# A change to a kernel

A Trainium2 kernel in Tile. Each change is traced through the code before it is run; then its result is given, and at the end why.

## The inputs

From the reference program:

~~~python
D_MODEL = 1024
BATCH = 1
SEQ = 2048
DEPTH = 1
MLSTM_HEADS = 4
MLSTM_HEAD_DIM = 128
MLSTM_WIDTH = MLSTM_HEADS * MLSTM_HEAD_DIM
MLSTM_CHUNK = 128
N_GATES = 4 * MLSTM_HEADS
MLA_HEADS = 4
QK_NOPE = 128
QK_ROPE = 64
V_HEAD = 128
Q_LORA = 256
KV_LORA = 128
MLA_WIDTH = MLA_HEADS * V_HEAD
Q_BLOCK = 128
ROPE_THETA = 10000.0
D_MIX = MLSTM_WIDTH + MLA_WIDTH
OFF_Q = 0
OFF_K = OFF_Q + MLSTM_WIDTH
OFF_V = OFF_K + MLSTM_WIDTH
OFF_O = OFF_V + MLSTM_WIDTH
OFF_G = OFF_O + MLSTM_WIDTH
OFF_CQ = OFF_G + N_GATES
OFF_CKV = OFF_CQ + Q_LORA
OFF_KR = OFF_CKV + KV_LORA
IN_COLS = OFF_KR + QK_ROPE
D_FF = 2816
CONV_WIDTH = 3
PLE_DIM = 256
EPS = 1e-6
kernel_name = 'hybrid_mlstm_mla_convffn_block'
_drawn_inputs = setup_inputs
def setup_inputs(seed: int = 0) -> dict:
    key = jax.random.key(seed)
    ks = jax.random.split(key, 24)
    f32 = jnp.float32
    def nrm(k, shape, scale):
        return jax.random.normal(k, shape, f32) * scale
    def gain(k, shape):
        return 1.0 + 0.02 * jax.random.normal(k, shape, f32)
    gate_i = nrm(ks[4], (DEPTH, 2, MLSTM_HEADS), 0.1)
    gate_f = jnp.linspace(3.0, 6.0, MLSTM_HEADS, dtype=f32) + nrm(ks[5], (DEPTH, 2, MLSTM_HEADS), 0.1)
    b_gates = jnp.stack([gate_i, gate_f], axis=2).reshape(DEPTH, N_GATES)
    return {
        'x': nrm(ks[0], (BATCH, SEQ, D_MODEL), 1.0),
        'p': nrm(ks[1], (DEPTH, BATCH, SEQ, PLE_DIM), 1.0),
        'ln_mix_g': gain(ks[2], (DEPTH, D_MODEL)),
        'w_in': nrm(ks[3], (DEPTH, D_MODEL, IN_COLS), D_MODEL ** -0.5),
        'b_gates': b_gates,
        'conv_qk_w': nrm(ks[6], (DEPTH, CONV_WIDTH, 2 * MLSTM_WIDTH), CONV_WIDTH ** -0.5),
        'conv_qk_b': nrm(ks[7], (DEPTH, 2 * MLSTM_WIDTH), 0.02),
        'mlstm_norm_g': gain(ks[8], (DEPTH, MLSTM_WIDTH)),
        'q_norm_g': gain(ks[9], (DEPTH, Q_LORA)),
        'w_uq': nrm(ks[10], (DEPTH, Q_LORA, MLA_HEADS * (QK_NOPE + QK_ROPE)), Q_LORA ** -0.5),
        'kv_norm_g': gain(ks[11], (DEPTH, KV_LORA)),
        'w_ukv': nrm(ks[12], (DEPTH, KV_LORA, MLA_HEADS * (QK_NOPE + V_HEAD)), KV_LORA ** -0.5),
        'w_out': nrm(ks[13], (DEPTH, D_MIX, D_MODEL), D_MIX ** -0.5),
        'ln_ffn_g': gain(ks[14], (DEPTH, D_MODEL)),
        'w_up': nrm(ks[15], (DEPTH, D_MODEL, 2 * D_FF), D_MODEL ** -0.5),
        'conv_ffn_w': nrm(ks[16], (DEPTH, CONV_WIDTH, 2 * D_FF), CONV_WIDTH ** -0.5),
        'conv_ffn_b': nrm(ks[17], (DEPTH, 2 * D_FF), 0.02),
        'w_down': nrm(ks[18], (DEPTH, D_FF, D_MODEL), D_FF ** -0.5),
        'ple_norm_g': gain(ks[19], (DEPTH, D_MODEL)),
        'w_ple_gate': nrm(ks[20], (DEPTH, D_MODEL, D_MODEL), D_MODEL ** -0.5),
        'w_ple_proj': nrm(ks[21], (DEPTH, PLE_DIM, D_MODEL), PLE_DIM ** -0.5),
        'ple_post_g': gain(ks[22], (DEPTH, D_MODEL)),
        'final_g': gain(ks[23], (D_MODEL,)),
    }
def setup_inputs(seed=0):
    import zlib
    import numpy as np
    out = dict(_drawn_inputs(seed))
    spreads = {}
    factors = {'ln_mix_g': 4.211,
     'conv_qk_b': 64.0,
     'mlstm_norm_g': 31.963,
     'q_norm_g': 8.0,
     'kv_norm_g': 8.0,
     'ln_ffn_g': 4.344,
     'conv_ffn_b': 4.432,
     'ple_norm_g': 64.0,
     'ple_post_g': 56.512,
     'final_g': 8.462}
    for name, (base, spread) in spreads.items():
        noise = np.random.default_rng([zlib.crc32(name.encode()), seed]).standard_normal(out[name].shape)
        drawn = base * np.exp(spread * noise) if base else spread * noise
        out[name] = __import__('jax').numpy.asarray(drawn.astype(out[name].dtype))
    for name, factor in factors.items():
        out[name] = (out[name] * factor).astype(out[name].dtype)
    return out
~~~

## The kernel

This version passes the check below. Parts that the changes do not touch are left out, as marked.

~~~python
from contextlib import ExitStack
import itertools
from itertools import chain
import concourse.bass as bass
import concourse.tile as tile
from concourse import mybir
from concourse.masks import make_identity
from concourse._compat import with_exitstack
F32 = mybir.dt.float32
F32R = mybir.dt.float32r
BF16 = mybir.dt.bfloat16
AF = mybir.ActivationFunctionType
ALU = mybir.AluOpType
AX = mybir.AxisListType
PSUM = bass.MemoryType.PSUM
DRAM = bass.MemoryType.DRAM
P = 128
S = 2048
D = 1024
KT = D // P
NT = S // P
NH = 4
# ... lines 23 to 28 left out
DFF = 2816
NC2 = DFF // P
PLE = 256
EPS = 1e-6
SB = 512
# ... lines 34 to 38 left out
    for _ in range(n):
# ... lines 40 to 42 left out
def _rot(kind, idx):
    idx = list(idx)
    i = 0
    while True:
        yield f"{kind}{idx[i % len(idx)]}"
        i += 1
class Block:
    def __init__(self, ctx, tc, d):
        self.ctx, self.tc, self.nc, self.d = ctx, tc, tc.nc, d
        nc = self.nc
        self.px = ctx.enter_context(tc.tile_pool(name="px", bufs=1))
        self.pw = ctx.enter_context(tc.tile_pool(name="pw", bufs=1))
        self.cst = ctx.enter_context(tc.tile_pool(name="cst", bufs=1))
        self.sm1 = ctx.enter_context(tc.tile_pool(name="sm1", bufs=1))
        self.smp = ctx.enter_context(tc.tile_pool(name="smp", bufs=12))
        self.place = ctx.enter_context(tc.tile_pool(name="place", bufs=1))
        self.dram = ctx.enter_context(tc.tile_pool(name="dram", bufs=1, space=DRAM))
        self.ident = self.cst.tile([P, P], F32, name="ident")
        make_identity(nc, self.ident)
        self.nhalf = self.cst.tile([P, 8], F32, name="nhalf")
        nc.vector.memset(self.nhalf, -0.5)
        self.gt = self.cst.tile([P, 16, 16], F32, name="gt")
        dt = self.dram.tile
        self.qk_d = dt([NT, P, 8, P], F32, name="qk_d")
        self.v_d = dt([NT, P, 512], F32, name="v_d")
        self.o_d = dt([NT, P, 512], F32, name="o_d")
        self.rest_d = dt([P, 4, S], F32, name="rest_d")
        self.q_d = dt([NH, 8, P, 2, 256], F32, name="q_d")
        self.vv_d = dt([P, NT, P], F32, name="vv_d")
        self.ri_d = dt([NT, NH, P], F32, name="ri_d")
        self.wo_d = dt([NH, P, D], F32, name="wo_d")
        self.cb_d = dt([NT, P, NH, 129], F32, name="cb_d")
        self.kn_d = dt([NT, P, NH, P], F32, name="kn_d")
        self.row_d = dt([P, 2, P], F32, name="row_d")
        self.r_d = dt([S], F32, name="r_d")
        self.y_d = dt([NT, P, 8, P], F32, name="y_d")
# ... lines 79 to 88 stand in the diff
    def stat(self, n, name):
        t = self.smp.tile([P, 1 if n == 1 else 8], F32, name=name, tag="c1" if n == 1 else "c8")
        return t[:, 0:n]
    def split(self, src, hi, lo, act=True, sub=None):
        nc = self.nc
        if act:
            nc.scalar.copy(hi, src)
        else:
            nc.vector.tensor_copy(hi, src)
        (sub or nc.vector).tensor_tensor(lo, src, _f(hi), op=ALU.subtract)
    def split_g(self, src, g, hi, lo):
        nc = self.nc
        nc.scalar.activation(hi, src, AF.Copy, scale=g)
        nc.vector.scalar_tensor_tensor(lo, src, g, _f(hi), op0=ALU.mult, op1=ALU.subtract)
    def mm3(self, out, lh, ll, rh, rl, first, last, more=False):
        mm = lambda *a, **k: self.nc.tensor.matmul(*a, **k, skip_group_check=more)
# ... lines 105 to 115 stand in the diff
        self.nc.sync.dma_start(tile_, ap.unsqueeze(0).broadcast_to([P, n]))
        return tile_
    def run(self, out):
        def pools(es, side, *names):
            for n, b in names:
                setattr(self, "p" + n, es.enter_context(self.tc.tile_pool(
                    name=n, bufs=b, space=PSUM, side=side, reuse_waits="tile")))
# ... lines 123 to 135 left out
    def two(self, shape=None, name="fp"):
        self.nf = getattr(self, "nf", -1) + 1
        pool, tag = ((self.pfa, "fa"), (self.pfb, "fb"))[self.nf % 2]
        return pool.tile(shape or [P, D], F32, name=name, tag=tag)
    def bank(self, shape=None, name="bk"):
# ... lines 141 to 143 left out
    def in_proj(self):
# ... lines 145 to 147 left out
        wrot, rrot, trot, srot = _rot("w", (*range(9), 13)), _rot("w", range(9, 13)), _rot("t", range(4)), _rot("s", range(3))
        w_in = d["w_in"][0].rearrange("(a b p) c -> a p b c", b=2, p=P)
        def load_w(c0, n, before=None):
            out, raws = [], []
            def load(k2, parts=1):
                raw = self.at(next(rrot), [P, 2, 512], name="wraw")
                for i in range(parts):
                    bs = slice(2 * i // parts, 2 * (i + 1) // parts)
                    nc.sync.dma_start(raw[:, bs, :n], w_in[k2, :, bs, c0:c0 + n])
                raws.append(raw)
                return raw
            if before:
                load(0, 2)
                before(0)
                load(1, 2)
                before(1)
                load(2)
                load(3)
            for k2 in range(KT // 2):
                if k2 == len(raws):
                    load(k2)
                raw = raws[k2]
                for b in range(2):
                    w = self.at(next(wrot), [P, 2, 512], F32R, "wsp")
                    self.split_g(raw[:, b, :n], gcol[:, 2 * k2 + b:2 * k2 + b + 1], w[:, 0, :n], w[:, 1, :n])
                    out.append(w)
            return out
# ... lines 175 to 187 left out
        def ssq_x(st, x_t):
            sq = self.at("w13", [P, KT, P], name="x_sq")
# ... lines 190 to 203 left out
        def rest(st):
# ... lines 205 to 213 left out
            cos, sin, tt = sc[:, 0], sc[:, 1], sc[:, 2:6]
            nn = self.at(f"t{2 + st % 3}", [P, 512], name="nn")
            ssq = self.stat(2, "ssq2")
# ... lines 217 to 246 left out
        def first(f):
            fs = slice(4 * f, 4 * f + 4)
# ... lines 249 to 252 left out
        for st in range(NT + LAG_X):
# ... lines 254 to 271 left out
        for st in range(NT):
# ... lines 273 to 282 left out
        for st in range(NT):
# ... lines 284 to 289 left out
        for _ in gates:
# ... lines 291 to 299 left out
        side = chain(self.absorb(), self.q_up())
        urot, wrot = _rot("u", (0, 1, 2)), _rot("w", (6, 9, 10, 11))
        def load_qk(j):
# ... lines 303 to 305 left out
            for f in range(2):
                w = self.at(next(wrot), [P, 4, 2, P], F32R, "wqk")
                for k in range(4):
                    kt = 4 * f + k
# ... lines 310 to 406 left out
        raws = []
# ... lines 408 to 417 left out
        raw = self.at(place, [P, 1024], name="kvr")
# ... lines 419 to 443 left out
        for kt in range(2):
# ... lines 445 to 451 left out
        raw = load(0)
        yield from pause(5)
        for kt in range(2):
# ... lines 455 to 478 left out
        for kt in range(2):
# ... lines 480 to 487 left out
        raw = load(0)
        for _ in range(3):
# ... lines 490 to 542 left out
        gt = self.gt.rearrange("p (r f h) c -> p r f h c", r=2, f=2)
# ... lines 544 to 547 left out
        slots = iter([m[:, i] for m in mem for i in range(m.shape[1])])
# ... lines 549 to 574 left out
        pt = pbank()
# ... lines 576 to 598 left out
        pt = self.pml.tile([P, 2, 16], F32, name="gps", tag="ml")
        nc.tensor.matmul(pt, sel, mg, start=True, stop=True)
# ... lines 601 to 608 left out
        pt = self.pml.tile([P, 16], F32, name="gps", tag="ml")
# ... lines 610 to 613 left out
        pt = pbank()
# ... lines 615 to 621 left out
        nc.scalar.activation(em, em, AF.Exp, scale=-1.0)
# ... lines 623 to 639 left out
        pt = pbank()
# ... lines 641 to 781 left out
    def attend_begin(self):
# ... lines 783 to 790 left out
        def split_q(h, pr):
            q = qv[h, pr]
            qs = self.at("u2" if (h, pr) != (0, 0) else "w2", [P, 2, 256], F32R, "q_s")
# ... lines 794 to 797 left out
        def score_bank(s, kb):
            h, qt = s.h, s.qt
            qh, ql, qr = [t[:, (qt % 2) * P:(qt % 2) * P + P] for t in qv[h, qt // 2]]
            ks = slice(kb * 512, (kb + 1) * 512)
# ... lines 802 to 819 left out
        def expo(s, kb):
            if kb % 2 == 0:
                s.pe = self.at(next(prot), [P, 2, 512], name="pe")
            nc.scalar.activation(s.pe[:, kb % 2], s.banks[kb], AF.Exp, bias=s.nm, scale=ASCALE,
                                 accum_out=s.rs[:, kb:kb + 1])
# ... lines 825 to 829 left out
        self.steps = load_q, split_q, score_bank, start, soft, expo
# ... lines 831 to 834 left out
        self.first = cur = start(0, 0)
# ... lines 836 to 844 left out
    def attend(self, side):
# ... lines 846 to 860 left out
        def pv(w, half):
            h, pr, pts = w.h, w.pr, w.pts
# ... lines 863 to 865 left out
            for kb in (2 * half, 2 * half + 1):
                for j in range(4):
                    kt = kb * 4 + j
                    ks = slice(kt * P, (kt + 1) * P)
# ... lines 870 to 894 left out
        for i, (h, qt) in enumerate(seq):
# ... lines 896 to 906 left out
            if nxt is None:
                self.ps0 = self.pml.tile([P, 512], F32, name="wo0", tag="ml")
# ... lines 909 to 933 left out
        for _ in side:
            pass
    def norm_load(self, h, g, ssq_junk):
        nc = self.nc
        ssq = self.stat(1, "nt_s")
        nc.scalar.activation(ssq_junk, h, AF.Square, accum_out=ssq)
        r = self.rsq(ssq, 1, 1.0 / D)
        nc.vector.scalar_tensor_tensor(h, h, r, g, op0=ALU.mult, op1=ALU.mult)
    def transpose_out(self, xn, otag, dst, two=True):
# ... lines 943 to 949 left out
        for f in range(2):
            for j in range(4):
                kt = f * 4 + j
# ... lines 953 to 957 left out
        raw = self.at(("w13", "w13", "w13", "w13", "w13", "w12", "u2", "w0")[k], [P, D], name="wor")
# ... lines 959 to 982 left out
    def out_proj(self):
# ... lines 984 to 991 left out
        g2 = self.row_bcast(self.at("w10", [P, D], name="g2"), d["ln_ffn_g"][0], D)
        prev = None
        self.orot = _rot("t", range(6))
        sums = self.sums(0)
        for c in range(NT):
# ... lines 997 to 1006 left out
            if c == 14:
                self.up_prep(0)
                self.up_load(1)
            for hf in range(2):
                fs = slice(hf * 512, (hf + 1) * 512)
                begun = c == 0 and hf == 0
                ps = self.ps0 if begun else self.bank()
                self.out_mm(ps, y, range(4 if begun else 0, KT), fs)
                nc.vector.tensor_tensor(xt[:, fs], xt[:, fs], ps, op=ALU.add)
            nc.sync.dma_start(self.h1_d[c], xt)
            self.norm_load(xt, g2, self.at(f"t{6 + c % 2}", [P, D], BF16, "junk"))
            if prev is not None:
                self.transpose_out(*prev, two=False)
            prev = (xt, "w11", self.x2_d[:, :, c * P:(c + 1) * P])
            y, xt = nxt
        self.pending = prev
    def load_taps(self):
        d = self.d
        self.cw = []
        for a in range(4):
            cw = self.at(f"t{a}", [2 * NC2, P], name="fcwr")
            src = d["conv_ffn_w"][0, a] if a < 3 else d["conv_ffn_b"][0]
            self.nc.sync.dma_start(cw, src.rearrange("(j p) -> j p", p=P))
            self.cw.append(cw)
    def ffn_taps(self):
        nc = self.nc
        nct = 2 * NC2
        self.taps = self.cst.tile([P, 4, nct], F32, name="fcw")
        self.edge = self.cst.tile([P, nct, 2], F32, name="edge")
        for a, cw in enumerate(self.cw):
            pc = self.tbank([P, nct])
            nc.tensor.transpose(pc, cw, self.ident[:nct, :nct])
            nc.vector.tensor_copy(self.taps[:, a, :], pc)
    OPX = {"B11": (8, 9), "T1": (12, 13), "T2": (14, 15), "B21": (0, 1), "T3": (2, 3), "T4": (4, 5), "B22": (6, 7)}
# ... lines 1041 to 1047 stand in the diff
        t0 = b * 2 * SB
        ops = {} if b else {n: self.op_places(0, n) for n in ("B11", "T1", "T2")}
        if not b:
            self.xop = ops
        for k in range(4):
            src = lambda i: self.x2_d[:, k + i // 2 * 4, t0 + i % 2 * SB:t0 + i % 2 * SB + SB]
            yield from self.sum4(src, lambda i: self.t_d[b, i, :, k], {n: t[k] for n, t in ops.items()})
    def wsums(self, g):
# ... lines 1056 to 1061 stand in the diff
    def sum4(self, src, dst, ops):
        nc = self.nc
        r = []
        for i in range(4):
            r.append(self.at(f"t{i}", [P, SB], name="tsum"))
            nc.sync.dma_start(r[i], src(i))
        b11, b12, b21, b22 = r
        t1 = b12
        tt = nc.vector.tensor_tensor
        if ops:
            self.split(b11, *ops["B11"])
        else:
            yield
            t1 = self.at(self.p1tag, [P, SB], name="tsum1")
        tt(t1, b12, b11, op=ALU.subtract)
        tt(b22, b22, t1, op=ALU.subtract)
        tt(b11, b22, b11, op=ALU.subtract)
        tt(b21, b21, b22, op=ALU.subtract)
        if ops:
            self.split(b12, *ops["T1"])
            self.split(b22, *ops["T2"])
        for i, t in enumerate((t1, b22, b11, b21)):
            if not ops or i > 1:
                nc.sync.dma_start(dst(i), t)
        yield
    def op_places(self, blk, n):
        kk = self.BLOCKS[blk][2]
        out = []
        self.units = getattr(self, "units", {})
        for k in range(kk):
            x = self.OPX[n][k // 2] if kk == 4 else self.OPX3[n][k]
            key = blk, x
            if key not in self.units:
                self.units[key] = [self.at(f"x{x}", [P, 2, 2, SB], F32R, "op"), 0]
            t, e = self.units[key]
            self.units[key][1] += 1
            out.append((t[:, e, 0], t[:, e, 1]))
        return out
    def load_op(self, blk, n):
        ops = self.xop[n] = self.op_places(blk, n)
# ... lines 1102 to 1107 stand in the diff
                    src = self.t_d[blk, int(n[1]) - 1, :, k]
                else:
                    o = blk * 2 * SB + (int(n[2]) - 1) * SB
                    src = self.x2_d[:, (int(n[1]) - 1) * 4 + k, o:o + SB]
# ... lines 1112 to 1120 stand in the diff
            return self.down_load(i)
        b, c = divmod(i, NC2)
        w = lambda half, k0, k1: self.d["w_up"][0, k0 * P:k1 * P, (half * NC2 + c) * P:(half * NC2 + c + 1) * P].rearrange(
            "(k p) c -> p k c", p=P)
        tags = ("w12", "w13", "w0", "w1")
        self.raw = getattr(self, "raw", {})
        if b == 0:
            g, v = [self.at(t, [P, KT, P], name="fwr") for t in tags[i % 2 * 2:i % 2 * 2 + 2]]
            nc.sync.dma_start(g, w(0, 0, KT))
            nc.sync.dma_start(v, w(1, 0, KT))
            self.raw[i] = g, v
            return
        g = self.at(tags[0], [P, KT, P], name="fwr")
        nc.sync.dma_start(g, w(0, 0, KT))
        v = self.at(tags[1], [P, 4, P], name="fwr")
        nc.sync.dma_start(v, w(1, 4, KT))
        sv, sg = [self.at(t, [P, D], name="fws") for t in tags[2:]]
        nc.sync.dma_start(sv, self.s_d[c, 0])
        nc.sync.dma_start(sg, self.s_d[c, 1])
        self.raw[i] = g, v, sv, sg
    def down_load(self, i):
        nc = self.nc
        g, pr = divmod(i - self.NUP, 8)
        n = 2 * self.BLOCKS[2 + g][2]
        tags = ("w12", "w13", "w0", "w1")[i % 2 * 2:i % 2 * 2 + 2]
        raw = []
        for e, tag in enumerate(tags):
            t = self.at(tag, [P, n, P], name="hraw")
            o = (2 * pr + e) * P
# ... lines 1150 to 1154 left out
        self.raw[i] = raw
    def down_out(self, i, which=(0, 1)):
        g, pr = divmod(i - self.NUP, 8)
# ... lines 1158 to 1163 left out
    def up_pair(self, src):
# ... lines 1165 to 1167 left out
        if len(tags) == 1:
            t = self.at(tags[0], [P, 2, n], F32R, "fw2")
            hi, lo = t[:, 0], t[:, 1]
        else:
            hi, lo = [self.at(t, [P, n], F32R, "fw1") for t in tags]
        self.split(src, hi, lo)
        return [(hi[:, o:o + n // 2], lo[:, o:o + n // 2]) for o in (0, n // 2)]
    def up_prep(self, i):
        nc = self.nc
        b, c = divmod(i, NC2) if i < self.NUP else (0, None)
        flat = lambda t: t.rearrange("p k c -> p (k c)")
        raw = self.raw.pop(i)
        ops = {}
        g = flat(raw[0])
        ops["A11"], ops["A12"] = self.up_pair(g)
        n = g.shape[1]
        a22 = flat(raw[1]) if b else flat(raw[1])[:, n // 2:]
        d = self.at(("w2", "w10")[i % 2], [P, 2, n // 2], F32R, "fwd")
        self.split(a22, d[:, 0], d[:, 1])
        ops["A22"] = d[:, 0], d[:, 1]
        if b:
            sv, sg = raw[2:]
        else:
            sv, sg = flat(raw[1]), g
            lo, hi = slice(0, n // 2), slice(n // 2, n)
            tt = nc.vector.tensor_tensor
            tt(sv[:, hi], sv[:, lo], sv[:, hi], op=ALU.add)
            tt(sv[:, lo], g[:, lo], sv[:, lo], op=ALU.subtract)
        ops["S3"], ops["S1"] = self.up_pair(sv)
        keep = c is not None and not b
        if keep:
            nc.sync.dma_start(self.s_d[c, 0], sv)
        if not b:
            tt(sg[:, lo], sv[:, hi], sg[:, lo], op=ALU.subtract)
            tt(sg[:, hi], sg[:, hi], sg[:, lo], op=ALU.subtract)
        ops["S2"], ops["S4"] = self.up_pair(sg)
        if keep:
            nc.sync.dma_start(self.s_d[c, 1], sg)
        self.ops = getattr(self, "ops", {})
        self.ops[i] = ops
    def up_down(self, out):
        nc = self.nc
        taps, edge = self.taps, self.edge
        tt = nc.vector.tensor_tensor
        add = lambda o, a, b: tt(o, a, b, op=ALU.add)
        L, H = slice(0, SB), slice(SB, 2 * SB)
        NUP, blocks = self.NUP, self.BLOCKS
        self.hrot = _rot("", ("u0", "u2", "u1", "w11", "w7"))
        class Pair:
            pass
        def prod(out, w, x, more=False):
            wh, wl = w
            ops = self.xop[x]
            first, last = not more, len(ops) - 1
            for a, lo in ((wh, 0), (wl, 0), (wh, 1)):
                for k, parts in enumerate(ops):
                    nc.tensor.matmul(out, a[:, k * P:(k + 1) * P], parts[lo], start=first,
                                     stop=lo == 1 and k == last, skip_group_check=more)
                    first = False
        def rest_y(s):
            prod(s.y, s.ops["A22"], "T4", True)
# ... lines 1229 to 1234 stand in the diff
                add(s.uv[:, 2:2 + SB], s.p1, s.y)
        def rest_z(s):
            prod(s.z, s.ops["S4"], "B22", True)
# ... lines 1238 to 1243 stand in the diff
            b, c = divmod(s.i, NC2)
            u = s.uv if half else s.ug
            ct = half * NC2 + c
            if b:
                nc.vector.tensor_copy(u[:, 0:2], edge[:, ct])
            else:
                nc.vector.memset(u[:, 0:2], 0.0)
            t = self.at(("w7", "w11")[half], [P, 2 * SB], name="fgv")
            nc.scalar.activation(t, u[:, 0:2 * SB], AF.Identity, bias=taps[:, 3, ct:ct + 1], scale=taps[:, 0, ct:ct + 1])
            for tap in (1, 2):
                nc.vector.scalar_tensor_tensor(t, u[:, tap:tap + 2 * SB], taps[:, tap, ct:ct + 1], t,
                                               op0=ALU.mult, op1=ALU.add)
            nc.scalar.copy(edge[:, ct], u[:, 2 * SB:2 * SB + 2])
# ... lines 1257 to 1260 left out
            tt(t, s.val, t, op=ALU.mult)
            if b:
                nc.sync.dma_start(self.hid_d[c, :, 2 * SB - 1:4 * SB - 1], t)
            else:
                nc.sync.dma_start(self.hid_d[c, :, 0:2 * SB - 1], t[:, 1:])
            if s.i < NUP - 1:
                return
            nct = 2 * NC2
            e = self.cst.tile([P, 2, nct], F32, name="elast")
            self.hl = self.cst.tile([P, NC2], F32, name="hlast")
            tt(e[:, 0], edge[:, :, 0], taps[:, 0], op=ALU.mult)
            tt(e[:, 1], edge[:, :, 1], taps[:, 1], op=ALU.mult)
            tt(e[:, 0], e[:, 0], taps[:, 3], op=ALU.add)
            tt(e[:, 0], e[:, 0], e[:, 1], op=ALU.add)
            nc.scalar.activation(e[:, 1, 0:NC2], e[:, 0, 0:NC2], AF.Silu)
            tt(self.hl, e[:, 1, 0:NC2], e[:, 0, NC2:nct], op=ALU.mult)
        def turn(s, f):
            xn, otag, dst = self.pending
            if f == 0:
                self.pend_o = self.at(otag, [P, KT, P], name="nt_o")
            pt = s.spare.rearrange("p (k t) -> p k t", t=P)
            for j in range(4):
                kt = f * 4 + j
                nc.tensor.transpose(pt[:, j, :], xn[:, kt * P:(kt + 1) * P], self.ident)
# ... lines 1285 to 1294 stand in the diff
            then = blk + 1 if j == blocks[blk][1] - 1 and blk + 1 < len(blocks) else None
# ... lines 1296 to 1307 stand in the diff
            prod(x, s.ops["A11"], "B11")
            if s.seeded:
                nc.scalar.copy(s.y, x)
            else:
                s.p1 = self.at(f"t{6 + i}", [P, SB], name="p1")
                nc.scalar.copy(s.p1, x)
            if s.down:
                s.o = outs.pop(i)
# ... lines 1316 to 1340 stand in the diff
                    nc.scalar.copy(s.ug[:, 2 + SB:2 + 2 * SB], s.y)
                else:
                    add(s.ug[:, 2 + SB:2 + 2 * SB], s.p1, s.y)
            if i in steps:
                next(steps[i])
            if i == 1:
                turn(s, 1)
# ... lines 1348 to 1375 stand in the diff
                nc.scalar.copy(c22, s.y)
                add(c22, c22, s.z)
                s.o += self.down_out(NUP, (1,))
                add(s.o[1][:, H], s.o[1][:, H], c22)
                outs[i + 1] = self.down_out(i + 1)
# ... lines 1381 to 1386 stand in the diff
                if not s.seeded:
                    add(s.uv[:, 2 + SB:2 + 2 * SB], s.uv[:, 2 + SB:2 + 2 * SB], s.z)
                if i in steps:
                    self.p1tag = f"t{6 + i % 2}"
                    next(steps[i])
            if i == 0:
                load(0, "T4")
# ... lines 1394 to 1534 stand in the diff
_INS = ['x', 'p', 'ln_mix_g', 'w_in', 'b_gates', 'conv_qk_w', 'conv_qk_b', 'mlstm_norm_g',
        'q_norm_g', 'w_uq', 'kv_norm_g', 'w_ukv', 'w_out', 'ln_ffn_g', 'w_up', 'conv_ffn_w',
        'conv_ffn_b', 'w_down', 'ple_norm_g', 'w_ple_gate', 'w_ple_proj', 'ple_post_g', 'final_g']
def _rope_table():
    import numpy as np
    pos = np.arange(S, dtype=np.float32)
    inv = (10000.0 ** (-np.arange(0, 64, 2) / 64.0)).astype(np.float32)
    ang = pos[:, None] * inv[None, :]
    return np.stack([np.cos(ang), np.sin(ang)], axis=1).astype(np.float32)
def kernel(**inputs):
    import numpy as _np
# ... lines 1546 to 1550 left out
    src = {n: _np.ascontiguousarray(inputs[n]) for n in _INS}
    src["rope"] = _rope_table()
    turned = lambda a: _np.ascontiguousarray(a.T.reshape(-1, P, S).transpose(1, 0, 2))
    heads = lambda a, n, o=0: a[0].reshape(-1, NH, n)[:, :, o:o + P].transpose(2, 1, 0)
    src["w_uq_turned"] = _np.ascontiguousarray(heads(src["w_uq"], 192))
# ... lines 1556 to 1561 stand in the diff
        d[name] = nc.dram_tensor(f"in_{name}", a.shape, mybir.dt.from_np(a.dtype), kind="ExternalInput").ap()
    d["out"] = nc.dram_tensor("out_0", (1, S, D), F32, kind="ExternalOutput").ap()
    with _tile.TileContext(nc) as tc:
        body(tc, d)
    r = _run(nc, [arrays], core_ids=[0])
    return r.results[0]["out_0"]
~~~

## The check

Each version is built for the chip and then run in the instruction-level simulator with its race detector on. The run must end, and the outputs must be finite and agree with the reference within bounds. A version can fail by a data race, a semaphore race, a deadlock, NaN or inf, wrong values, a read of memory that it has not written, or a refusal by the build. The simulator fills memory that was never written with NaN and refuses most reads of bytes that still belong to an earlier tile. Tile gives a tile its slot at its first write; tiles of one tag take their slots in the order in which the code first writes them, while other ready work may be reordered; a deadlock over slots is found when the kernel is built.

## Change 1, to the kernel above

~~~diff
--- before.py
+++ after.py
@@ -79,10 +79,11 @@
         self.h1_d = dt([NT, P, D], F32, name="h1_d")
         self.x2_d = dt([P, KT, S], F32, name="x2_d")
         self.t_d = dt([2, 4, P, 4, 512], F32, name="t_d")
-        self.tw_d = dt([3, 4, P, 4, 512], F32, name="tw_d")
+        self.tw_d = dt([4, 4, P, 4, 512], F32, name="tw_d")
         self.s_d = dt([NC2, 2, P, D], F32, name="s_d")
         self.hid_d = dt([NC2, P, S], F32, name="hid_d")
         self.h2_d = dt([NT, P, D], F32, name="h2_d")
+        self.pj_d = dt([NT, 2, P, SB], F32, name="pj_d")
     def at(self, tag, shape, dt=F32, name=None):
         pool = {"x": self.px, "w": self.pw}.get(tag[0], self.place)
         return pool.tile(shape, dt, name=name or f"pl_{tag}", tag=tag)
@@ -105,11 +106,11 @@
         mm(out, ll, rh, start=first, stop=False)
         mm(out, lh, rl, start=False, stop=False)
         mm(out, lh, rh, start=False, stop=last)
-    def rsq(self, ssq, n, inv):
+    def rsq(self, ssq, n, inv, r=None):
         nc = self.nc
         t = self.stat(n, "rsm")
         nc.gpsimd.tensor_scalar(t, ssq, inv, EPS, op0=ALU.mult, op1=ALU.add)
-        r = self.stat(n, "rsr")
+        r = self.stat(n, "rsr") if r is None else r
         nc.gpsimd.tensor_tensor(r, t, self.nhalf[:, :n], op=ALU.pow)
         return r
     def row_bcast(self, tile_, ap, n):
@@ -1041,7 +1042,8 @@
     OPX3 = {"B11": (8, 8, 9), "T1": (9, 12, 12), "T2": (14, 14, 15), "B21": (15, 0, 0), "T3": (2, 2, 3), "T4": (3, 4, 4),
             "B22": (6, 6, 7)}
     NUP = 2 * NC2
-    BLOCKS = ((0, NC2, 4), (NC2, NC2, 4), (2 * NC2, 8, 4), (2 * NC2 + 8, 8, 4), (2 * NC2 + 16, 8, 3))
+    BLOCKS = ((0, NC2, 4), (NC2, NC2, 4), (2 * NC2, 8, 4), (2 * NC2 + 8, 8, 4), (2 * NC2 + 16, 8, 3),
+              (2 * NC2 + 24, 8, 4))
     PAIRS = (("w3", "w4"), ("x10",), ("w5", "w6"), ("x11",), ("w8", "w9"))
     def sums(self, b):
         nc = self.nc
@@ -1056,6 +1058,28 @@
         kk = self.BLOCKS[2 + g][2]
         for k in range(kk):
             yield from self.sum4(lambda i: self.w_down(g, k, i), lambda i: self.tw_d[g, i, :, k], {})
+    def gsums(self):
+        tt, stt = self.nc.vector.tensor_tensor, self.nc.vector.scalar_tensor_tensor
+        for k in range(4):
+            r = []
+            for i in range(4):
+                r.append(self.at(f"t{i}", [P, SB], name="tsum"))
+                self.nc.sync.dma_start(r[i], self.w_gate(k, i))
+            b11, b12, b21, b22 = r
+            yield
+            t1 = self.at(self.p1tag, [P, SB], name="tsum1")
+            g1, g2, n1 = self.g3[:, k:k + 1], self.g3[:, k + 4:k + 5], self.ng3[:, k:k + 1]
+            tt(t1, b12, b11, op=ALU.subtract)
+            self.nc.vector.tensor_scalar(t1, t1, g1, None, op0=ALU.mult)
+            stt(b22, b22, g2, t1, op0=ALU.mult, op1=ALU.subtract)
+            stt(b11, b11, n1, b22, op0=ALU.mult, op1=ALU.add)
+            stt(b21, b21, g2, b22, op0=ALU.mult, op1=ALU.subtract)
+            for i, t in enumerate((t1, b22, b11, b21)):
+                self.nc.sync.dma_start(self.tw_d[3, i, :, k], t)
+            yield
+    def w_gate(self, k, i):
+        kt = k + i // 2 * 4
+        return self.d["w_ple_gate"][0, kt * P:(kt + 1) * P, i % 2 * SB:i % 2 * SB + SB]
     def w_down(self, g, k, i):
         kt = 8 * g + k + i // 2 * self.BLOCKS[2 + g][2]
         return self.d["w_down"][0, kt * P:(kt + 1) * P, i % 2 * SB:i % 2 * SB + SB]
@@ -1102,6 +1126,8 @@
         for k, (hi, lo) in enumerate(ops):
             if blk == 3 and n == "B11" and not k:
                 self.orot = _rot("t", range(8))
+            if blk == 5 and not k and n in ("B11", "T4"):
+                self.orot = _rot("t", (0, 1, 2, 3, 4, 5, 7) if n == "B11" else (0, 1, 3, 7))
             raw = self.at(next(self.orot), [P, SB], name="opr")
             if blk < 2:
                 if n[0] == "T":
@@ -1112,9 +1138,14 @@
             elif n[0] == "T":
                 src = self.tw_d[blk - 2, int(n[1]) - 1, :, k]
             else:
-                src = self.w_down(blk - 2, k, 2 * (int(n[1]) - 1) + int(n[2]) - 1)
+                i = 2 * (int(n[1]) - 1) + int(n[2]) - 1
+                src = self.w_down(blk - 2, k, i) if blk < 5 else self.w_gate(k, i)
             self.nc.sync.dma_start(raw, src)
-            self.split(raw, hi, lo)
+            if blk == 5 and n[0] == "B":
+                kt = k + (int(n[1]) - 1) * 4
+                self.split_g(raw, self.g3[:, kt:kt + 1], hi, lo)
+            else:
+                self.split(raw, hi, lo)
     def up_load(self, i):
         nc = self.nc
         if i >= self.NUP:
@@ -1229,6 +1260,8 @@
             if s.down:
                 add(s.o[1][:, L], s.o[1][:, L], s.y)
                 nc.sync.dma_start(self.h2_d[2 * s.pr + 1], s.o[1])
+            elif s.gate:
+                gate.part(s, 1, 0, s.y)
             elif s.seeded:
                 nc.scalar.copy(s.uv[:, 2:2 + SB], s.y)
             else:
@@ -1238,6 +1271,9 @@
             if s.down:
                 add(s.o[0][:, H], s.o[0][:, H], s.z)
                 nc.sync.dma_start(self.h2_d[2 * s.pr], s.o[0])
+            elif s.gate:
+                add(s.c12, s.c12, s.z)
+                gate.part(s, 0, 1, s.c12)
             else:
                 add(s.ug[:, 2 + SB:2 + 2 * SB], s.ug[:, 2 + SB:2 + 2 * SB], s.z)
         def conv(s, half):
@@ -1285,10 +1321,17 @@
             nc.scalar.copy(self.pend_o[:, f * 4:f * 4 + 4], pt)
             if f:
                 nc.sync.dma_start(dst, self.pend_o)
+        self.g3, self.ng3 = self.gt[:, 2, 0:KT], self.gt[:, 3, 0:KT]
+        nc.sync.dma_start(self.g3, self.d["g3_turned"])
+        nc.vector.tensor_scalar(self.ng3, self.g3, -1.0, None, op0=ALU.mult)
         prev, n = None, blocks[-1][0] + blocks[-1][1]
         sums, wsums = self.sums(1), chain(*[self.wsums(g) for g in range(3)])
         steps = {**{c: sums for c in (6, 9, 12, 15)}, **{NC2 + c: wsums for c in range(4, 15)}}
-        ple, outs = self.ple(out), {}
+        gsums = self.gsums()
+        steps.update({NC2 + c: gsums for c in range(15, 19)})
+        outs = {}
+        gate = self.gate = Gate(self, out)
+        NG = NUP + 24
         for i in range(n):
             blk = max(q for q, bl in enumerate(blocks) if bl[0] <= i)
             j = i - blocks[blk][0]
@@ -1296,12 +1339,12 @@
             def load(b, name):
                 if b is not None:
                     self.load_op(b, name)
-            def side(*at):
-                if blk == len(blocks) - 1 and j in at:
-                    self.spare = s.spare
-                    next(ple)
+            def side(at):
+                gate.beside(s, at, prev.spare if at % 2 and prev else s.spare)
             s = Pair()
-            s.i, s.ops, s.down, s.pr = i, self.ops.pop(i), i >= NUP, j
+            s.i, s.ops, s.pr = i, self.ops.pop(i), j
+            s.up, s.down, s.gate = i < NUP, NUP <= i < NG, i >= NG
+            s.h, s.done, s.sq = [], [0, 0], {}
             xy, zs = self.two([P, 2, SB], "fxy"), self.two([P, 2, SB], "fzs")
             x, s.y, s.z, s.spare = xy[:, 0], xy[:, 1], zs[:, 0], zs[:, 1]
             s.seeded = i > 1
@@ -1316,25 +1359,28 @@
             if i == 0:
                 load(0, "B21")
             load(then, "B11")
-            side(7)
+            side(1)
             prod(s.z, s.ops["S1"], "T1")
             if s.seeded and not s.down:
-                s.p5 = self.at(f"t{6 + i % 2}", [P, SB], name="p5")
+                s.p5 = self.at("t4" if s.gate else f"t{6 + i % 2}", [P, SB], name="p5")
                 nc.scalar.copy(s.p5, s.z)
             load(then, "T1")
-            side(7)
+            side(2)
             if i == 1:
                 turn(s, 0)
             if prev:
                 rest_y(prev)
-                if not prev.down:
+                if prev.up:
                     conv(prev, 1)
             if j == 0 and blk:
                 load(blk, "T4")
-            side(2, 3, 4, 6)
+            side(3)
             prod(s.y, s.ops["S2"], "T2", s.seeded)
             if s.down:
                 add(s.o[0][:, H], s.o[0][:, H], s.y)
+            elif s.gate:
+                s.c12 = self.at(f"t{2 + i % 2}", [P, SB], name="c12")
+                nc.scalar.copy(s.c12, s.y)
             else:
                 s.ug = self.at(f"u{i % 2}", [P, 2 * SB + 2], name="ug")
                 if s.seeded:
@@ -1348,28 +1394,32 @@
             if i == 0:
                 load(0, "T3")
             load(then, "T2")
-            side(7)
-            if i + 1 < n:
+            side(4)
+            if i + 1 < NG:
                 self.up_prep(i + 1)
-            if i + 2 < n:
+            if i + 2 < NG:
                 self.up_load(i + 2)
-            side(5)
             prod(x, s.ops["A12"], "B21", True)
             if s.down:
                 add(s.o[0][:, L], s.o[0][:, L], x)
+            elif s.gate:
+                gate.part(s, 0, 0, x)
             else:
                 nc.scalar.copy(s.ug[:, 2:2 + SB], x)
-            side(7)
+            side(5)
+            if NG <= i + 1 < n:
+                self.up_prep(i + 1)
             if prev:
                 rest_z(prev)
-                if not prev.down:
+                if prev.up:
                     conv(prev, 0)
             if j == 0 and blk:
                 load(blk, "B22")
             if i == NUP - 1:
                 outs[NUP] = self.down_out(NUP, (0,))
-            if i > NUP and i + 1 < n:
+            if NUP < i < NG - 1:
                 outs[i + 1] = self.down_out(i + 1)
+            side(6)
             prod(s.y, s.ops["S3"], "T3", True)
             if i == NUP:
                 c22 = self.at("t7", [P, SB], name="c22")
@@ -1381,6 +1431,9 @@
             elif s.down:
                 add(s.o[1][:, H], s.o[1][:, H], s.y)
                 add(s.o[1][:, H], s.o[1][:, H], s.z)
+            elif s.gate:
+                add(s.p5, s.p5, s.y)
+                gate.part(s, 1, 1, s.p5)
             else:
                 s.uv = self.at("u2", [P, 2 * SB + 2], name="uv")
                 add(s.uv[:, 2 + SB:2 + 2 * SB], s.p5 if s.seeded else s.p1, s.y)
@@ -1394,141 +1447,136 @@
                 load(0, "B22")
             load(then, "B21")
             load(then, "T3")
+            side(7)
             prev = s
-        next(ple)
         rest_y(prev)
         rest_z(prev)
-        for _ in ple:
-            pass
-    def ple(self, out):
-        nc, d = self.nc, self.d
-        rrot = _rot("w", (0, 1))
-        def load_w(src, k, place, halves=None):
-            w = self.at(f"x{place}", [P, 2, D], F32R, "pw")
-            for f, tag in enumerate(halves or (next(rrot),)):
-                m = D // len(halves or "1")
-                fs = slice(f * m, f * m + m)
-                raw = self.at(tag, [P, m], name="pwr")
-                nc.sync.dma_start(raw, src[k * P:(k + 1) * P, fs])
-                self.split(raw, w[:, 0, fs], w[:, 1, fs])
-            return w
-        def prep_p(st):
-            pt = self.at(f"s{st % 3}", [P, 2, P], name="p_t")
-            nc.sync.dma_start(pt, d["p_turned"][:, :, st * P:(st + 1) * P])
-            ph = self.at(f"t{st % 2}", [P, 2, 2, P], F32R, "ph")
-            self.split(pt, ph[:, 0], ph[:, 1])
-            return ph
-        def norm_x(st):
-            h2 = self.at(("w13", "w2", "w3")[st % 3], [P, D], name="h2")
-            nc.sync.dma_start(h2, self.h2_d[st])
-            ssq = self.stat(1, "nt_s")
-            nc.scalar.activation(self.at("t6", [P, D], BF16, "junk"), h2, AF.Square, accum_out=ssq)
-            r = self.rsq(ssq, 1, 1.0 / D)
-            xn = self.at("w12", [P, D], name="xn")
+class Gate:
+    def __init__(self, b, out):
+        self.b, self.nc, self.d, self.out = b, b.nc, b.d, out
+        self.first = b.NUP + 24
+        self.ph, self.bank, self.raws, self.pj = {}, {}, {}, []
+        self.hrot, self.pjrot = _rot("", ("u0", "w1", "u1", "u2")), _rot("", ("w11", "w7", "t7"))
+        q = [[(2 * p - 1, 0)] * (p > 0) + [(2 * p, 0)] + [(2 * p - 2, 1)] * (p > 0) + [(2 * p + 1, 1)] for p in range(NT // 2)]
+        self.quarters = iter(sum(q, []) + [(NT - 1, 0), (NT - 2, 1)])
+        self.rn, self.rp = b.gt[:, 0], b.gt[:, 1]
+    def prep_p(self, st):
+        b = self.b
+        pt = b.at(f"s{st % 3}", [P, 2, P], name="p_t")
+        self.nc.sync.dma_start(pt, self.d["p_turned"][:, :, st * P:(st + 1) * P])
+        ph = b.at(f"t{4 + st % 2}", [P, 2, 2, P], F32R, "ph")
+        b.split(pt, ph[:, 0], ph[:, 1])
+        return ph
+    def proj_weights(self):
+        b = self.b
+        self.wpj = []
+        for k, place in enumerate((13, 1)):
+            w = b.at(f"x{place}", [P, 2, D], F32R, "pw")
             for f in range(2):
-                fs = slice(f * 512, f * 512 + 512)
-                nc.vector.scalar_tensor_tensor(xn[:, fs], h2[:, fs], r, g3[f], op0=ALU.mult, op1=ALU.mult)
-            return h2, xn
-        def turn_x(st, xn):
-            x = self.at(f"x{10 + st % 2}", [P, 2, D], F32R, "x3s")
-            pt = self.two([P, KT, P], "nt_p")
-            for f in range(2):
-                for j in range(4):
-                    kt = f * 4 + j
-                    nc.tensor.transpose(pt[:, kt], xn[:, kt * P:(kt + 1) * P], self.ident)
-            for f in range(2):
-                fs = slice(f * 512, f * 512 + 512)
-                self.split(pt[:, f * 4:f * 4 + 4].rearrange("p k t -> p (k t)"), x[:, 0, fs], x[:, 1, fs])
-            return x
-        def proj(ph):
-            ps = self.two([P, D], "pjp")
-            for hf in range(2):
-                fs = slice(hf * 512, (hf + 1) * 512)
-                for k in range(2):
-                    self.mm3(ps[:, fs], ph[:, 0, k], ph[:, 1, k], wpj[k][:, 0, fs], wpj[k][:, 1, fs], k == 0, k == 1)
-            return ps
-        def turn_half(f):
-            pt = self.spare.rearrange("p (k t) -> p k t", t=P)
-            for j in range(4):
-                kt = f * 4 + j
-                nc.tensor.transpose(pt[:, j], xn[:, kt * P:(kt + 1) * P], self.ident)
-            raw = self.at(f"t{2 + f}", [P, SB], name="x3r")
-            nc.scalar.copy(raw, self.spare)
-            return raw
-        wpj, wg, h2n = [], [], {}
-        proj_w, gate_w = d["w_ple_proj"][0], d["w_ple_gate"][0]
-        wpj.append(load_w(proj_w, 0, 13, ("t0", "t1")))
-        wpj.append(load_w(proj_w, 1, 1, ("t2", "t3")))
-        yield
-        wg.append(load_w(gate_w, 0, 5, ("t0", "t1")))
-        yield
-        g3 = [self.row_bcast(self.at(f"t{4 + f}", [P, SB], name="g3"), d["ple_norm_g"][0, f * SB:f * SB + SB], SB) for f in range(2)]
-        yield
-        ph = prep_p(0)
-        h2n[0], xn = norm_x(0)
-        yield
-        x3r = [turn_half(0)]
-        yield
-        x3r.append(turn_half(1))
-        yield
-        wg.append(load_w(gate_w, 1, 8))
-        wg.append(load_w(gate_w, 2, 9))
-        wg.append(load_w(gate_w, 3, 12))
-        yield
-        h2n[1], xn = norm_x(1)
-        wg.append(load_w(gate_w, 4, 14))
-        yield
-        x = self.at("x10", [P, 2, D], F32R, "x3s")
-        for f in range(2):
-            fs = slice(f * 512, f * 512 + 512)
-            self.split(x3r[f], x[:, 0, fs], x[:, 1, fs])
-        wg.append(load_w(gate_w, 5, 15))
-        wg.append(load_w(gate_w, 6, 0))
-        yield
-        wg.append(load_w(gate_w, 7, 2))
-        ps0 = proj(ph)
-        yield
-        gpost, gfin = [self.at(f"x{3 + i}", [P, D], name="gpf") for i in range(2)]
-        self.row_bcast(gpost, d["ple_post_g"][0], D)
-        self.row_bcast(gfin, d["final_g"], D)
-        for st in range(NT):
-            e = st % 2
-            h2 = h2n.pop(st)
-            pj = self.at(("w8", "w9")[e], [P, D], name="pj")
-            ps = proj(ph) if st else ps0
-            ssq = self.stat(1, "psq")
-            nc.scalar.activation(pj, ps, AF.Square, accum_out=ssq)
-            r = self.rsq(ssq, 1, 1.0 / D)
-            nc.vector.scalar_tensor_tensor(pj, ps, r, gpost, op0=ALU.mult, op1=ALU.mult)
-            gt = self.at(("w4", "w5")[e], [P, D], name="gate")
+                fs = slice(f * SB, f * SB + SB)
+                raw = b.at(f"t{2 * k + f}", [P, SB], name="pwr")
+                self.nc.sync.dma_start(raw, self.d["w_ple_proj"][0, k * P:(k + 1) * P, fs])
+                b.split(raw, w[:, 0, fs], w[:, 1, fs])
+            self.wpj.append(w)
+        self.gpost = b.row_bcast(b.at("x5", [P, D], name="gpf"), self.d["ple_post_g"][0], D)
+        self.stage = b.at("x7", [P, 4, SB], name="pjs")
+        self.ph[0] = self.prep_p(0)
+    def proj(self, st, f, ps):
+        b, nc = self.b, self.nc
+        fs = slice(f * SB, f * SB + SB)
+        ph = self.ph[st]
+        for k in range(2):
+            b.mm3(ps, ph[:, 0, k], ph[:, 1, k], self.wpj[k][:, 0, fs], self.wpj[k][:, 1, fs], k == 0, k == 1)
+        if f == 0:
+            self.ssq = b.stat(2, "psq")
             if st + 1 < NT:
-                ph, xnext = prep_p(st + 1), turn_x(st + 1, xn)
-            if st + 2 < NT:
-                h2n[st + 2], xn = norm_x(st + 2)
-            cuts = (0, 512, 1024) if st < NT - 1 else (0, 512, 768, 1024)
-            s2 = self.stat(len(cuts) - 1, "ps2")
-            for i in range(len(cuts) - 1):
-                fs = slice(cuts[i], cuts[i + 1])
-                ps = self.two([P, cuts[i + 1] - cuts[i]], "pgp")
-                for k in range(KT):
-                    ks = slice(k * P, (k + 1) * P)
-                    self.mm3(ps, x[:, 0, ks], x[:, 1, ks], wg[k][:, 0, fs], wg[k][:, 1, fs], k == 0, k == KT - 1)
-                nc.scalar.activation(gt[:, fs], ps, AF.Sigmoid)
-                nc.vector.tensor_tensor(pj[:, fs], pj[:, fs], gt[:, fs], op=ALU.mult)
-                nc.vector.tensor_tensor(h2[:, fs], h2[:, fs], pj[:, fs], op=ALU.add)
-                nc.scalar.activation(gt[:, fs], h2[:, fs], AF.Square, accum_out=s2[:, i:i + 1])
-                if st < NT - 1 or cuts[i + 1] < D:
-                    nc.vector.tensor_tensor(h2[:, fs], h2[:, fs], gfin[:, fs], op=ALU.mult)
-            st2 = self.stat(1, "ps3")
-            nc.vector.tensor_reduce(st2, s2, axis=AX.X, op=ALU.add)
-            if st == NT - 1:
-                nc.vector.tensor_tensor(h2[:, fs], h2[:, fs], gfin[:, fs], op=ALU.mult)
-            r2 = self.rsq(st2, 1, 1.0 / D)
-            nc.vector.tensor_scalar(h2[:, 0:512], h2[:, 0:512], r2, None, op0=ALU.mult)
-            nc.sync.dma_start(out[0, st * P:(st + 1) * P, 0:512], h2[:, 0:512])
-            nc.scalar.activation(h2[:, 512:1024], h2[:, 512:1024], AF.Copy, scale=r2)
-            nc.sync.dma_start(out[0, st * P:(st + 1) * P, 512:1024], h2[:, 512:1024])
-            x = xnext
+                self.ph[st + 1] = self.prep_p(st + 1)
+        o = self.stage[:, (2 * st + f) % 4]
+        nc.scalar.activation(o, ps, AF.Square, accum_out=self.ssq[:, f:f + 1])
+        nc.vector.tensor_tensor(o, ps, self.gpost[:, fs], op=ALU.mult)
+        nc.sync.dma_start(b.pj_d[st, f], o)
+        if f:
+            s1 = b.stat(1, "ps1")
+            nc.vector.tensor_tensor(s1, self.ssq[:, 0:1], self.ssq[:, 1:2], op=ALU.add)
+            b.rsq(s1, 1, 1.0 / D, self.rp[:, st:st + 1])
+    def load_tile(self, st):
+        b, nc = self.b, self.nc
+        h = self.ha = b.at("w0", [P, D], name="ha")
+        nc.sync.dma_start(h, b.h2_d[st])
+        ssq = b.stat(1, "nt_s")
+        nc.scalar.activation(b.at("t6", [P, D], BF16, "junk"), h, AF.Square, accum_out=ssq)
+        b.rsq(ssq, 1, 1.0 / D, self.rn[:, st:st + 1])
+    def turn(self, i, e, f, ps):
+        b, nc = self.b, self.nc
+        if f == 0:
+            self.raws.setdefault(i, []).append(b.at(f"w{12 + e}", [P, KT, P], name="gwr"))
+        pt = ps.rearrange("p (k t) -> p k t", t=P)
+        for j in range(4):
+            kt = f * 4 + j
+            nc.tensor.transpose(pt[:, j], self.ha[:, kt * P:(kt + 1) * P], b.ident)
+        nc.scalar.copy(self.raws[i][e][:, f * 4:f * 4 + 4], pt)
+        if e and f:
+            b.raw[i] = self.raws.pop(i)
+    def load_pj(self):
+        for st, f in itertools.islice(self.quarters, 1):
+            pj = self.b.at(next(self.pjrot), [P, SB], name="pj")
+            self.nc.sync.dma_start(pj, self.b.pj_d[st, f])
+            self.pj.append((st, f, pj))
+    def load_h(self, st):
+        h = self.b.at(next(self.hrot), [P, D], name="hb")
+        self.nc.sync.dma_start(h, self.b.h2_d[st])
+        return h
+    def part(self, s, e, f, c):
+        b, nc = self.b, self.nc
+        st = 2 * s.pr + e
+        fs = slice(f * SB, f * SB + SB)
+        self.load_pj()
+        g = c if f else b.at("t5", [P, SB], name="gate")
+        nc.scalar.activation(g, c, AF.Sigmoid, scale=self.rn[:, st:st + 1])
+        *which, pj = self.pj.pop(0)
+        assert which == [st, f]
+        h = s.h[e]
+        nc.vector.scalar_tensor_tensor(pj, pj, self.rp[:, st:st + 1], g, op0=ALU.mult, op1=ALU.mult)
+        nc.vector.tensor_tensor(h[:, fs], h[:, fs], pj, op=ALU.add)
+        if not s.done[e]:
+            s.sq[e] = b.stat(2, "ps2")
+        nc.scalar.activation(b.at("t6", [P, SB], name="junk"), h[:, fs], AF.Square, accum_out=s.sq[e][:, f:f + 1])
+        s.done[e] += 1
+        if s.done[e] < 2:
+            return
+        s2 = b.stat(1, "ps3")
+        nc.vector.tensor_tensor(s2, s.sq[e][:, 0:1], s.sq[e][:, 1:2], op=ALU.add)
+        r = b.rsq(s2, 1, 1.0 / D)
+        for q in range(2):
+            qs = slice(q * SB, q * SB + SB)
+            nc.vector.scalar_tensor_tensor(h[:, qs], h[:, qs], r, self.gfin[q], op0=ALU.mult, op1=ALU.mult)
+            nc.sync.dma_start(self.out[0, st * P:(st + 1) * P, qs], h[:, qs])
+    def beside(self, s, at, bank):
+        b, i = self.b, s.i
+        q = i - self.first
+        if q == -8 and at == 7:
+            self.proj_weights()
+        if -7 <= q < -1 and at < 7:
+            n = (q + 7) * 6 + at - 2
+            if 0 <= n < 2 * NT:
+                self.proj(*divmod(n, 2), bank)
+        if q < -2:
+            return
+        if -1 <= q < 7 and at in (1, 2, 4, 5):
+            e, f = divmod(at - 1 if at < 3 else at - 2, 2)
+            self.turn(i + 1, e, f, bank)
+            if f and 2 * (q + 1) + e + 1 < NT:
+                self.load_tile(2 * (q + 1) + e + 1)
+        if q == -2 and at == 7:
+            self.load_tile(0)
+        if q == -1 and at == 7:
+            self.load_pj()
+            self.load_pj()
+        if q >= 0 and at in (2, 4):
+            s.h.append(self.load_h(2 * q + at // 2 - 1))
+        if q == 1 and at == 1:
+            self.gfin = [b.row_bcast(b.at(f"t{f}", [P, SB], name="gfin"), self.d["final_g"][f * SB:f * SB + SB], SB)
+                         for f in range(2)]
 @with_exitstack
 def body(ctx, tc, d):
     Block(ctx, tc, d).run(d["out"])
@@ -1556,6 +1604,7 @@
     ukv = src.pop("w_ukv")
     src["w_ukv_turned"] = _np.ascontiguousarray(_np.stack([heads(ukv, 256), heads(ukv, 256, P)], axis=1))
     src["g_turned"] = _np.ascontiguousarray(src.pop("ln_mix_g")[0].reshape(KT, P).T)
+    src["g3_turned"] = _np.ascontiguousarray(src.pop("ple_norm_g")[0].reshape(KT, P).T)
     src["x_turned"], src["p_turned"] = turned(src["x"][0]), turned(src.pop("p")[0, 0])
     for name, a in src.items():
         arrays[f"in_{name}"] = a
~~~

### Trace

1. The hunks, in order.
 - `__init__`: `tw_d` gets a fourth block; a new DRAM buffer `pj_d` [NT,2,P,SB].
 - `rsq`: optional result operand `r`.
 - `BLOCKS`: a sixth block (68, 8, 4), so 76 trips.
 - `gsums`, `w_gate`: gate weight sums through t0..t3 and `p1tag` into `tw_d[3]`.
 - `load_op`: new t rotations for block 5; `split_g` by `g3` for the B operands.
 - `rest_y`, `rest_z`, main loop: `s.gate` branches, tiles `c12` (t2/t3) and `p5` (t4), `side(1..7)`.
 - `g3`, `ng3`: slices of `gt`, by DMA and a Vector op.
 - `ple` removed; `Gate` added, with tags x13, x1, x5, x7, t0..t7, s0..s2, w0, w1, w7, w11..w13, u0..u2, and PSUM halves named `spare`.
 - host: `g3_turned`, [128, 8].

2. Does `gsums` form the right products? `t1` is g1(b12-b11); `stt(b22, b22, g2, t1, mult, subtract)` gives g2·b22 - t1; `b11` with n1 = -g1 gives T2 - g1·b11; `b21` gives g2·b21 - T2. These are the `sum4` formulas with gains. Four k with two yields each make 8 calls; trips 37..40 call twice each, 8. It writes `tw_d[3]`, and block 5 reads `tw_d[blk - 2]` = 3. Agreement.

3. Is `g3` written before it is read? `nc.sync.dma_start(self.g3, self.d["g3_turned"])` stands before the loop, and `ng3` follows by a tile dependency. `gt[:, 2, 0:KT]` and the source are both [128, 8]. The first reader is `gsums` at trip 37. Closed.

4. Does the transposed operand reach `up_prep(68)`? At i=67, q=-1. For at = 1, 2, 4, 5, `divmod` gives (0,0), (0,1), (1,0), (1,1). The last sets `b.raw[68]`, and `up_prep(i + 1)` runs after `side(5)`. `ha` for tile 0 is loaded at q=-2, at=7; tile 1 after (0,1). At q=6 the turns build trip 75, and tile 15 is the last loaded. w0 last carried raw 67, consumed by `up_prep(67)` within trip 66, before that load. Names and order hold.

5. When does the projection run? `n = (q + 7) * 6 + at - 2`. At q=-7 (i=61), at=2..6 gives n=0..4; q=-6 gives 5..10; a middle trip q=-4 gives 17..22; q=-2 (i=66) gives 29, 30, 31. All 32 halves fall in trips 61..66. Each writes `bank`, a half of a zs PSUM tile, and is evacuated by `nc.scalar.activation(o, ps, AF.Square, ...)` into `o = self.stage[:, (2 * st + f) % 4]`.

6. Are the tags taken at q=-8 (i=60) free? Pool `px` has `bufs=1`, so each x tag is one slot. Block 4 (trips 60..67) has kk=3, so `op_places` uses `OPX3`: B11 8,8,9; T1 9,12,12; T2 14,14,15; B21 15,0,0; T3 2,2,3; T4 3,4,4; B22 6,6,7. Pairs use x10 and x11. So x13, x1 and x5 were left by block 3 and are free after its last use in `rest_y(prev)` at trip 60. x7 is in the list: B22's k=2 operand lives there.

7. Which of the two x7 tiles is first, and how long does it live? At trip 60, j=0, so `load(blk, "B22")` runs and splits k=2 into the block 4 x7 tile. Then `side(7)` at the end of that trip runs `self.stage = b.at("x7", [P, 4, SB], name="pjs")`. Its first write is the Square of `proj(0, 0)` at trip 61, hence behind the B22 tile. That tile is read by `prod(s.z, s.ops["S4"], "B22", True)` for every s of block 4. For s.i=67 this happens in `rest_z(prev)` at trip 68. So `stage` gets its slot only after trip 68's PE work.

8. Can the work up to trip 68 go on while `stage` waits? `proj` at trip 61 writes into a `spare` half of zs, and that zs tile cannot be released until the Square and the `tensor_tensor` by `gpost` have read it. Both write `o`, which belongs to `stage`. The same holds for the banks at trips 62 through 66: every one of the 32 halves needs `stage`. Could enough PSUM exist to hold them all? `two([P, 2, SB])` is 2 × 512 fp32, two 2 KiB banks. Trips 61..66 each use their own `s.spare` at an even `at`, so six zs tiles would be held: 12 banks. The Trainium skill gives PSUM 8 banks per partition. The pool sizes are on left-out lines, but no size can reach 12.

9. Could reordering undo the wait? The release of the old x7 tile needs the matmuls of trip 67. These need PSUM for xy and zs of trip 67, each coming from its own rotating tag in trip order. The zs of an early trip stays unreleased because its reader waits for `stage`; so the later zs is never granted. Ready work can move ahead, but trip 67's products never become ready. The cycle is: stage → B22 matmul of trip 67 → zs of trip 67 → release of a zs from trips 61..66 → Square → stage. It does not depend on timing.

10. A similar overlap: at trip 67 `load(then, "B11")` writes the block 5 x9, which still holds T1's k=0 of block 4, read by the following `prod(s.z, s.ops["S1"], "T1")`. Does that also lock? That product needs S1 and PSUM but nothing from the new B11, so the split merely waits. No cycle there. x13, x1 and x5 return to block 5 at trips 67 and 68, after the projection's last use at 66.

11. Operands elsewhere: `split_g` reads SBUF raw data with a [P,1] scale; the Pool `pow` touches only SBUF; each Vector op in `proj` and `part` has at most one PSUM input. Nothing illegal appears there.

12. Weighing: the formulas, names and DRAM order hold up. The x7 slot is claimed while block 4 still owns it through trip 68, and the projections that need it hold more PSUM than exists. This is certain on every schedule and is met while slots are assigned, before any value is computed. The forecast is a deadlock found at the build.

Verdict before the run: it deadlocks (chance of passing: 4 in 100).

### Result

The version deadlocked.

~~~text
DeadlockException: Deadlock detected!
Tile fh_23685 (needed by I-23686, InstDMACopy from kernel.py::1192) is waiting for a slot of tag 'u1' of pool 'place' (bufs=1); all of that tag's slots are held by fh_23337.
Tile hraw_23833 (needed by I-23834, InstDMACopy from kernel.py::1182) is waiting for a slot of tag 'w13' of pool 'pw' (bufs=1); all of that tag's slots are held by hraw_23460.
Tile fh_23872 (needed by I-23873, InstDMACopy from kernel.py::1192) is waiting for a slot of tag 'w7' of pool 'pw' (bufs=1); all of that tag's slots are held by fh_23500.
Tile fh_24059 (needed by I-24060, InstDMACopy from kernel.py::1192) is waiting for a slot of tag 'u2' of pool 'place' (bufs=1); all of that tag's slots are held by fh_23683.
Tile op_24615 (needed by I-24623, InstActivation from kernel.py::102) is waiting for a slot of tag 'x8' of pool 'px' (bufs=1); all of that tag's slots are held by op_23208.
Tile op_24616 (needed by I-24627, InstActivation from kernel.py::102) is waiting for a slot of tag 'x9' of pool 'px' (bufs=1); all of that tag's slots are held by op_23209.
Tile pjs_23535 (needed by I-23594, InstActivation from kernel.py::1495) is waiting for a slot of tag 'x7' of pool 'px' (bufs=1); all of that tag's slots are held by op_23487.
Tile ph_23696 (needed by I-23697, InstTensorCopy from kernel.py::96) is waiting for a slot of tag 't5' of pool 'place' (bufs=1); all of that tag's slots are held by ph_23571.
Tile fw1_23635 (needed by I-23637, InstTensorCopy from kernel.py::96) is waiting for a slot of tag 'w5' of pool 'pw' (bufs=1); all of that tag's slots are held by fw1_23302.
Tile p_t_23881 (needed by I-23882, InstDMACopy from kernel.py::1466) is waiting for a slot of tag 's0' of pool 'place' (bufs=1); all of that tag's slots are held by p_t_23694.
Tile p_t_23942 (needed by I-23943, InstDMACopy from kernel.py::1466) is waiting for a slot of tag 's1' of pool 'place' (bufs=1); all of that tag's slots are held by p_t_23755.
[cut]
~~~

## Trying a fix

Steps 7 to 9 found this fault: `pjs_23535` waits for `x7`, held by `op_23487`, block 4's third B22 operand. The repair must house `stage` outside block 4's places. `gpost` fills only half of `x5`, so two staging halves fit beside it.

~~~diff
--- before.py
+++ after.py
@@ -1479,6 +1479,6 @@
                 b.split(raw, w[:, 0, fs], w[:, 1, fs])
             self.wpj.append(w)
-        self.gpost = b.row_bcast(b.at("x5", [P, D], name="gpf"), self.d["ple_post_g"][0], D)
-        self.stage = b.at("x7", [P, 4, SB], name="pjs")
+        self.stage = b.at("x5", [P, 2 * D], name="pjs")
+        self.gpost = b.row_bcast(self.stage[:, 0:D], self.d["ple_post_g"][0], D)
         self.ph[0] = self.prep_p(0)
     def proj(self, st, f, ps):
@@ -1492,5 +1492,5 @@
             if st + 1 < NT:
                 self.ph[st + 1] = self.prep_p(st + 1)
-        o = self.stage[:, (2 * st + f) % 4]
+        o = self.stage[:, D + f * SB:D + f * SB + SB]
         nc.scalar.activation(o, ps, AF.Square, accum_out=self.ssq[:, f:f + 1])
         nc.vector.tensor_tensor(o, ps, self.gpost[:, fs], op=ALU.mult)
~~~

`x5` leaves block 3 at trip 60 and returns to block 5 at trip 68, after the last projection at 66, so no projection waits for B22. The shared tile is 2048 fp32, the size of an operand tile. Two staging halves instead of four only add waits for the stores to `pj_d`. The later t, w and u tags show no cycle when followed in code order. The main risk is a hidden fault after trip 67 or one resting on left-out lines. Chance of passing: 82 in 100.

The patched version passed the check.

The pass confirms that moving `stage` off `x7` removes the deadlock, and that no further fault remained for this check; it was not run on a chip. The patch cures the fault and keeps the whole change, at the cost of two staging halves in place of four. Each write must now wait for the store to `pj_d` of the half two before, a tighter order than before. The unchanged `OPX` places and t rotations passed with it.

## Why change 1 failed

The deciding rule, one slot per tag at `bufs=1` with first writes in code order, comes from the code and the check. A tile that evacuates PSUM must not wait for an operand whose last matmul can get its PSUM only after that evacuation.

Before the change, nothing in block 4's trips but its own operand asked for `x7`, and the old `ple` put its projection weights and gate weights only in places that block 4 left free or had finished with.

On a chip. The build stops while the instructions are being ordered, so no program exists and nothing reaches a chip.

The trace in hindsight. Steps 6 to 9 decided it, by the real cause.

Step 3 is false in "The first reader is `gsums` at trip 37": the `ng3` `tensor_scalar` reads `g3` before the loop.

Step 8 undercounts in "six zs tiles would be held: 12 banks": odd places use `prev.spare`, so trip 60's zs is held as well, seven tiles or 14 banks. The conclusion stands against 8.

Step 8 could not see the PSUM pool sizes, but bounded them. Step 10 held: the patched version keeps the `x9` place and passed.

To carry over. When a new staging tile takes a tag in a one-slot pool, list the places of the block live in those trips (here `OPX3`, not `OPX`) and find the old tile's last reader. If the new tile's first write must come before that reader can get its PSUM, the build deadlocks.
